# A change to a kernel

A Trainium2 kernel in Tile. Each change is traced through the code before it is run; then its result is given, and at the end why.

## The inputs

From the reference program:

~~~python
D_MODEL = 1024
BATCH = 1
SEQ = 1024
DEPTH = 1
M_HEADS = 4
M_QK = 128
M_V = 256
M_CHUNK = 128
A_HEADS = 8
A_DH = 64
A_DV = 2 * A_DH
Q_BLOCK = 128
ROPE_THETA = 10000.0
D_FF = 2816
CONV_W = 3
EPS = 1e-6
M_QK_W = M_HEADS * M_QK
M_V_W = M_HEADS * M_V
N_GATE = 4 * M_HEADS
A_QK_W = A_HEADS * 2 * A_DH
A_V_W = A_HEADS * A_DV
SPLITS = (M_QK_W, M_QK_W, M_V_W, M_V_W, N_GATE, A_QK_W, A_QK_W, A_V_W, D_MODEL, D_MODEL)
D_IN = sum(SPLITS)
kernel_name = "hybrid_mlstm_diffattn_convffn_encoder"
_first_inputs = setup_inputs
_narrow_inputs = setup_inputs
~~~

The reference program's inputs, by name, type and shape:

~~~text
x: float32 [1, 1024, 1024]
norm1: float32 [1, 1024]
w_in: float32 [1, 1024, 8208]
gate_bias: float32 [1, 16]
m_out_norm: float32 [1, 1024]
q_norm: float32 [1, 64]
k_norm: float32 [1, 64]
lam_q1: float32 [1, 64]
lam_k1: float32 [1, 64]
lam_q2: float32 [1, 64]
lam_k2: float32 [1, 64]
a_out_norm: float32 [1, 128]
p_a: float32 [1, 1024, 1024]
p_b: float32 [1, 1024, 1024]
w_o: float32 [1, 1024, 1024]
norm2: float32 [1, 1024]
w_up: float32 [1, 1024, 5632]
conv_w: float32 [1, 3, 1, 5632]
conv_b: float32 [1, 5632]
w_down: float32 [1, 2816, 1024]
~~~

## The kernel

This version passes the check below. Parts that the changes do not touch are left out, as marked.

~~~python
from contextlib import ExitStack
import numpy as np
import concourse.bass as bass
import concourse.tile as tile
from concourse import mybir
from concourse.masks import make_identity
from concourse._compat import with_exitstack
F32 = mybir.dt.float32
F32R = mybir.dt.float32r
AF = mybir.ActivationFunctionType
ALU = mybir.AluOpType
AX = mybir.AxisListType
PSUM = bass.MemoryType.PSUM
DRAM = bass.MemoryType.DRAM
P = 128
S = 1024
D = 1024
KT = D // P
NB = S // P
MH, MQK, MV = 4, 128, 256
AH, DH, DV = 8, 64, 128
DFF = 2816
NFF = DFF // P
EPS = 1e-6
LAM_INIT = 0.2
O_MQ, O_MK, O_MV, O_MO, O_MG = 0, 512, 1024, 2048, 3072
O_AQ, O_AK, O_AV, O_GA, O_GB = 3088, 4112, 5136, 6160, 7184
NEG = -1.0e30
def bc(ap, shape):
    return ap.broadcast_to(shape)
class Kern:
    def __init__(self, nc, tc, ctx, I):
        self.nc, self.tc, self.I = nc, tc, I
        self.wp = ctx.enter_context(tc.tile_pool(name="wp", bufs=1))
        self.cp = ctx.enter_context(tc.tile_pool(name="cp", bufs=1))
        self.dr = ctx.enter_context(tc.tile_pool(name="dr", bufs=1, space=DRAM))
        self.n = 0
    def nm(self, s):
        self.n += 1
        return f"{s}_{self.n}"
    def psum(self, ctx, small):
        self.pp = ctx.enter_context(self.tc.tile_pool(name=self.nm("pp"), bufs=1, space=PSUM))
        self.sm = small
    def big(self, dt=F32):
        return self.pp.tile([P, 1024], dt, tag="big", bufs=2, name=self.nm("big"))
    def small(self, dt=F32, tag="sm"):
        return self.pp.tile([P, 512], dt, tag=tag, bufs=self.sm[tag], name=self.nm(tag))
    def split(self, hi, lo, src, lo_eng=None):
        self.nc.scalar.copy(hi, src)
        (lo_eng or self.nc.vector).tensor_tensor(lo, src, hi.bitcast(F32), op=ALU.subtract)
    def wgran(self, loads, lo_eng=None):
        nc = self.nc
        raw = self.wp.tile([P, 1024], F32, tag="wraw", bufs=2, name=self.nm("wraw"))
        for view, src in loads:
            nc.sync.dma_start(view(raw), src)
        hi = self.wp.tile([P, 1024], F32R, tag="whi", bufs=3, name=self.nm("whi"))
        lo = self.wp.tile([P, 1024], F32R, tag="wlo", bufs=3, name=self.nm("wlo"))
        self.split(hi, lo, raw, lo_eng)
        return hi, lo
    def load_w(self, srcs, lo_eng=None):
        gr = []
        for g in range(2):
            loads, off = [], 0
            for s in srcs:
                n = s.shape[-1]
                loads.append((
                    lambda r, o=off, n=n: r.rearrange("p (k c) -> p k c", k=4)[:, :, o:o + n],
                    s[g * 512:(g + 1) * 512].rearrange("(k p) c -> p k c", p=P)))
                off += n
            hi, lo = self.wgran(loads, lo_eng)
            gr.append((hi.rearrange("p (k c) -> p k c", k=4), lo.rearrange("p (k c) -> p k c", k=4)))
        return lambda k: (gr[k // 4][0][:, k % 4], gr[k // 4][1][:, k % 4])
    def mm3(self, ps, a, b, start, stop):
        mm = self.nc.tensor.matmul
        mm(ps, a[0], b[0], start=start, stop=False)
        mm(ps, a[0], b[1], start=False, stop=False)
        mm(ps, a[1], b[0], start=False, stop=stop)
    def proj_cm(self, ps, w, c0, x, half):
        for _ in self.proj_cm_g(ps, w, c0, x, half):
            pass
    def proj_cm_g(self, ps, w, c0, x, half):
        t = slice(half * 512, half * 512 + 512)
        for k in range(KT):
            wh, wl = w(k)
            self.mm3(ps, (wh[:, c0:c0 + P], wl[:, c0:c0 + P]),
                     (x[0][k][:, t], x[1][k][:, t]), k == 0, k == KT - 1)
            if k % 2 == 1:
                yield
    def proj_tm(self, ps, w, x, blk):
        for _ in self.proj_tm_g(ps, w, x, blk):
            pass
    def proj_tm_g(self, ps, w, x, blk):
        t = slice(blk * P, blk * P + P)
        for k in range(KT):
            self.mm3(ps, (x[0][k][:, t], x[1][k][:, t]), w(k), k == 0, k == KT - 1)
            if k % 4 == 3:
                yield
def rstd_pow(K, out, ss, n, scr, width):
    K.nc.vector.tensor_scalar(scr, ss, 1.0 / n, EPS, op0=ALU.mult, op1=ALU.add)
    K.nc.gpsimd.tensor_tensor(out, scr, K.mhalf[:scr.shape[0], :width], op=ALU.pow)
def norm_transpose(K, xb, xT, gain, tmp, g4):
    nc = K.nc
    for half in range(2):
        xs = []
        for b4 in range(4):
            blk = half * 4 + b4
            x = xb(blk)
            ss = tmp.tile([P, 2], F32, tag="nss", bufs=4, name=K.nm("nss"))
            o = g4("nxs")
            nc.scalar.activation(o, x, AF.Square, accum_out=ss[:, 0:1])
            r = tmp.tile([P, 1], F32, tag="nr", bufs=4, name=K.nm("nr"))
            rstd_pow(K, r, ss[:, 0:1], D, ss[:, 1:2], 1)
            nc.vector.tensor_scalar(o, x, r, None, op0=ALU.mult)
            xs.append(o)
        for k in range(KT):
            ps = K.small()
            for b4 in range(4):
                nc.tensor.transpose(ps[:, b4 * P:(b4 + 1) * P], xs[b4][:, k * P:(k + 1) * P], K.ident)
            t = slice(half * 512, half * 512 + 512)
            nc.scalar.activation(xT[0][k][:, t], ps, AF.Copy, scale=gain[:, k:k + 1])
            nc.vector.scalar_tensor_tensor(xT[1][k][:, t], ps, gain[:, k:k + 1],
                                           xT[0][k][:, t].bitcast(F32), op0=ALU.mult, op1=ALU.subtract)
def mlstm(K, xn, gate_bias, ha_d):
    nc, tc, I = K.nc, K.tc, K.I
    w_in = I["w_in"][0]
    V, G, A, T = nc.vector, nc.gpsimd, nc.scalar, nc.tensor
    R = 36
    with tc.tile_pool(name="ml", bufs=1) as mp, ExitStack() as es:
        K.psum(es, {"sm": 4})
        def row(tag="rA", bufs=None):
            return mp.tile([R, 1024], F32, tag="r4", bufs=9, name=K.nm("row"))
        def c8(name):
            return mp.tile([R, 8], F32, tag=name, name=name)
        mom = K.cp.tile([P, 8], F32, tag="mom", name="mom")
        nc.sync.dma_start(mom, I["m_out_norm"][0].rearrange("(k p) -> p k", p=P))
        V.tensor_scalar(mom, mom, 0.5, None, op0=ALU.mult)
        graw = mp.tile([P, 8, 16], F32, tag="graw", name="graw")
        nc.sync.dma_start(graw, w_in[:, O_MG:O_MG + 16].rearrange("(k p) c -> p k c", p=P))
        gwh = K.wp.tile([P, 8, P], F32R, tag="whi", bufs=3, name="gwh")
        gwl = K.wp.tile([P, 8, P], F32R, tag="wlo", bufs=3, name="gwl")
        G.memset(gwh.bitcast(F32), 0.0)
        G.memset(gwl.bitcast(F32), 0.0)
        rb = mp.tile([R, 2], F32, tag="rb", name="rb")
        V.memset(rb, 0.0)
        for j, (src, dst) in enumerate(((0, 0), (8, 32), (4, 64), (12, 96))):
            A.copy(gwh[:, :, dst:dst + 4], graw[:, :, src:src + 4])
            V.tensor_tensor(gwl[:, :, dst:dst + 4], graw[:, :, src:src + 4],
                            gwh[:, :, dst:dst + 4].bitcast(F32), op=ALU.subtract)
            p0 = dst % 64
            nc.sync.dma_start(rb[p0:p0 + 4, j // 2:j // 2 + 1],
                              gate_bias[src:src + 4].rearrange("(p o) -> p o", o=1))
        gi, gf = row(), row()
        for half in range(2):
            ps = K.small()
            K.proj_cm(ps, lambda k: (gwh[:, k], gwl[:, k]), 0, xn, half)
            t = slice(half * 512, half * 512 + 512)
            A.activation(gi[:, t], ps[0:R], AF.Identity, bias=rb[:, 0:1])
            A.activation(gf[:, t], ps[64:64 + R], AF.Identity, bias=rb[:, 1:2])
        def ch(r):
            return r.rearrange("p (c l) -> p c l", l=P)
        FW, BW = slice(0, 4), slice(32, 36)
        rst, rneg = row(), row()
# ... lines 163 to 169 left out
        A.activation(e, e, AF.Exp, scale=-1.0)
        A.activation(e, e, AF.Ln, bias=1.0)
# ... lines 172 to 176 left out
        for t_ in (g, me, mn, mpv):
            G.memset(t_, 0.0)
        def scan(dst, a_, b_, rows, n, rev, op0, op1, init):
            s = slice(n - 1, None, -1) if rev else slice(0, n)
            V.tensor_tensor_scan(dst[rows, s], a_[rows, s], b_[rows, s], init, op0=op0, op1=op1)
# ... lines 182 to 199 left out
        def b8(t_):
            return bc(t_.rearrange("p (c o) -> p c o", o=1), [R, 8, P])
        nu = M
        V.tensor_tensor(ch(nu), ch(M), b8(mpv), op=ALU.max)
        u_d = K.dr.tile([R, 1024], F32, tag="u_d", name="u_d")
        iw_d = K.dr.tile([R, 1024], F32, tag="iw_d", name="iw_d")
        a1_d = K.dr.tile([R, 8], F32, tag="a1_d", name="a1_d")
# ... lines 207 to 213 left out
        V.tensor_tensor(e2, b, nu, op=ALU.add)
        A.activation(e2, e2, AF.Exp, scale=-1.0)
        V.tensor_tensor(ch(e1), ch(c), b8(gm), op=ALU.add)
        A.activation(e1, e1, AF.Exp)
        cols = []
        for nme, r_ in (("cT", c), ("e1T", e1), ("e2T", e2)):
            ps = K.small()
            for j in range(8):
                T.transpose(ps[:, j * R:(j + 1) * R], r_[:, j * P:(j + 1) * P], K.ident[:R, :R])
            t_ = mp.tile([P, 8, R], F32, tag=nme, name=nme)
            A.copy(t_.rearrange("p c r -> p (c r)"), ps[:, :8 * R])
            cols.append(t_)
        cT, e1T, e2T = cols
        a1b = mp.tile([P, 2, 32], F32, tag="a1b", name="a1b")
        for d in range(2):
            src = a1_d[32 * d:32 * d + 4, :].rearrange("r c -> (r c)").rearrange("(o n) -> o n", o=1)
            G.dma_start(a1b[:, d, :], bc(src, [P, 32]))
        def project(h):
            wqk = K.load_w([w_in[:, O_MQ + h * 128:O_MQ + h * 128 + 128], w_in[:, O_MK + h * 128:O_MK + h * 128 + 128]])
            qT = mp.tile([P, 1024], F32, tag="qT", bufs=2, name=K.nm("qT"))
            kT = mp.tile([P, 1024], F32, tag="kT", bufs=1, name=K.nm("kT"))
            for dst, c0, sc in ((qT, 0, 1.0), (kT, 128, MQK ** -0.5)):
                for half in range(2):
                    ps = K.small()
                    K.proj_cm(ps, wqk, c0, xn, half)
                    A.activation(dst[:, half * 512:half * 512 + 512], ps, AF.Copy, scale=sc)
            kt = mp.tile([P, 8, P], F32, tag="kt", bufs=2, name=K.nm("kt"))
            for half in range(2):
                ps = K.small()
                for j in range(4):
                    c_ = half * 4 + j
                    T.transpose(ps[:, j * P:(j + 1) * P], kT[:, c_ * P:(c_ + 1) * P], K.ident)
                A.copy(kt[:, half * 4:half * 4 + 4, :].rearrange("p c d -> p (c d)"), ps)
            wv = K.load_w([w_in[:, O_MV + h * MV:O_MV + (h + 1) * MV]])
            va = mp.tile([P, 8, MV + 1], F32, tag="va", bufs=2, name=K.nm("va"))
            G.memset(va[:, :, MV:MV + 1], 1.0)
            for bp in range(4):
                ps = K.small()
                for j in range(2):
                    K.proj_tm(ps[:, j * MV:(j + 1) * MV], wv, xn, bp * 2 + j)
                A.copy(va[:, bp * 2:bp * 2 + 2, 0:MV], ps.rearrange("p (j v) -> p j v", j=2))
            return qT, kT, kt, va
        def ogate(h):
            wo = K.load_w([w_in[:, O_MO + h * MV:O_MO + (h + 1) * MV]])
            t1 = mp.tile([P, 2, 1024], F32, tag="t1", bufs=1, name=K.nm("t1"))
            for cb in range(2):
                for half in range(2):
                    ps = K.small()
                    K.proj_cm(ps, wo, cb * P, xn, half)
                    A.activation(t1[:, cb, half * 512:half * 512 + 512], ps, AF.Tanh, scale=0.5)
            return t1
        def core(h, qT, kT, kt, va):
            st = K.big()
            for j in range(8):
                t = slice(j * P, (j + 1) * P)
                T.matmul(st[:, t], kT[:, t], qT[:, t], start=True, stop=True)
            dirs = []
            for d in range(2):
                rr = 32 * d + h
                pm = mp.tile([P, 1024], F32, tag="r4", bufs=9, name=K.nm("pm"))
# ... lines 274 to 281 left out
                qs = mp.tile([P, 1024], F32, tag="r4", bufs=9, name=K.nm("qs"))
                G.dma_start(qs, bc(iw_d[rr:rr + 1, :], [P, 1024]))
                G.tensor_tensor(qs, qT, qs, op=ALU.mult)
                kw = mp.tile([P, 8, P], F32, tag="r4", bufs=9, name=K.nm("kw"))
                V.tensor_tensor(kw, kt, bc(e1T[:, :, rr:rr + 1], [P, 8, P]), op=ALU.mult)
                dirs.append([pm, qs, kw, None])
            hs = mp.tile([P, 8, MV], F32, tag="hs", bufs=1, name=K.nm("hs"))
            for i in range(8):
                for d in range(2):
                    rr = 32 * d + h
                    pm, qs, kw, C = dirs[d]
                    j = i if d == 0 else 7 - i
                    t = slice(j * P, (j + 1) * P)
                    nps = K.small()
                    T.matmul(nps[:, :MV + 1], pm[:, t], va[:, j, :], start=True, stop=i == 0)
                    if i > 0:
                        T.matmul(nps[:, :MV + 1], qs[:, t], C, start=False, stop=True)
                    if i < 7:
                        kv = K.small()
                        T.matmul(kv[:, :MV + 1], kw[:, j, :], va[:, j, :], start=True, stop=True)
                        Cn = mp.tile([P, MV + 1], F32, tag="C", bufs=4, name=K.nm("C"))
                        if i == 0:
                            V.tensor_copy(Cn, kv[:, :MV + 1])
                        else:
                            V.scalar_tensor_tensor(Cn, C, a1b[:, d, h * 8 + j:h * 8 + j + 1], kv[:, :MV + 1],
                                                   op0=ALU.mult, op1=ALU.add)
                        dirs[d][3] = Cn
                    dn = mp.tile([P, 2], F32, tag="dn", bufs=4, name=K.nm("dn"))
# ... lines 310 to 317 left out
            ss = mp.tile([P, 16], F32, tag="mss", bufs=2, name=K.nm("mss"))
            junk = mp.tile([P, MV], F32, tag="mjunk", bufs=1, name=K.nm("mjunk"))
            for j in range(8):
                A.activation(junk, hs[:, j, :], AF.Square, accum_out=ss[:, j:j + 1])
            r8 = mp.tile([P, 8], F32, tag="mr8", bufs=2, name=K.nm("mr8"))
            rstd_pow(K, r8, ss[:, 0:8], MV, ss[:, 8:16], 8)
            for j in range(8):
                V.tensor_scalar(hs[:, j, :], hs[:, j, :], r8[:, j:j + 1], None, op0=ALU.mult)
            return hs
        def finish(h, hs, t1):
            for cb in range(2):
                for half in range(2):
                    t = slice(half * 512, half * 512 + 512)
                    ps = K.small()
                    for j in range(4):
                        T.transpose(ps[:, j * P:(j + 1) * P], hs[:, half * 4 + j, cb * P:(cb + 1) * P], K.ident)
                    V.tensor_scalar(t1[:, cb, t], t1[:, cb, t], 1.0, mom[:, 2 * h + cb:2 * h + cb + 1],
                                    op0=ALU.add, op1=ALU.mult)
                    V.tensor_tensor(t1[:, cb, t], t1[:, cb, t], ps, op=ALU.mult)
                nc.sync.dma_start(ha_d[(2 * h + cb) * P:(2 * h + cb + 1) * P, :], t1[:, cb, :])
        cur = project(0)
        for h in range(MH):
            hs = core(h, *cur)
            t1 = ogate(h)
            if h + 1 < MH:
                cur = project(h + 1)
            finish(h, hs, t1)
def attention(K, xn, hb_d, sig_d):
    nc, tc, I = K.nc, K.tc, K.I
    w_in = I["w_in"][0]
    V, G, A, T = nc.vector, nc.gpsimd, nc.scalar, nc.tensor
    with tc.tile_pool(name="at", bufs=1) as ap, ExitStack() as es:
        K.psum(es, {"pj": 1, "po": 1, "pt": 2})
        aon = ap.tile([P, 1], F32, tag="aon", name="aon")
        nc.sync.dma_start(aon, I["a_out_norm"][0].rearrange("(p o) -> p o", o=1))
        V.tensor_scalar(aon, aon, 1.0 - LAM_INIT, None, op0=ALU.mult)
        lq = ap.tile([P, 4, DH], F32, tag="gq", name="lq")
        for j, nme in enumerate(("lam_q1", "lam_k1", "lam_q2", "lam_k2")):
            nc.sync.dma_start(lq[:, j, :], bc(I[nme], [P, DH]))
        lam = ap.tile([P, 4], F32, tag="lam", name="lam")
# ... lines 358 to 363 left out
        cos = ap.tile([P, 8, 32], F32, tag="cos", name="cos")
        sin = ap.tile([P, 8, 2, 32], F32, tag="sin", name="sin")
        nc.sync.dma_start(cos, I["rope_cos"].rearrange("(b p) f -> p b f", p=P))
        nc.sync.dma_start(sin, I["rope_sin"].rearrange("(b p) (h f) -> p b h f", p=P, h=2))
        gq = ap.tile([P, 2, 2, DH], F32, tag="gq", name="gq")
        for c_ in range(2):
            nc.sync.dma_start(gq[:, 0, c_, :], bc(I["q_norm"], [P, DH]))
            nc.sync.dma_start(gq[:, 1, c_, :], bc(I["k_norm"], [P, DH]))
        V.tensor_scalar(gq[:, 0], gq[:, 0], DH ** -0.5, None, op0=ALU.mult)
        class Obj:
            pass
        def load_v(hp):
            o = Obj()
            o.w = K.load_w([w_in[:, O_AV + hp * 256:O_AV + hp * 256 + 256]], G)
            o.v = [(ap.tile([P, 8, DV], F32R, tag="vh", bufs=3, name=K.nm("vh")),
                    ap.tile([P, 8, DV], F32R, tag="vl", bufs=3, name=K.nm("vl"))) for _ in range(2)]
            return o
        def v_piece(o, bp):
            ps = K.small(tag="pj")
            for j in range(2):
                yield from K.proj_tm_g(ps[:, j * 256:(j + 1) * 256], o.w, xn, bp * 2 + j)
            p3 = ps.rearrange("p (j v) -> p j v", j=2)
            for hh in range(2):
                t = slice(bp * 2, bp * 2 + 2)
                K.split(o.v[hh][0][:, t, :], o.v[hh][1][:, t, :], p3[:, :, hh * DV:(hh + 1) * DV])
        def load_qk(h):
            o = Obj()
            o.w = K.load_w([w_in[:, O_AQ + h * 128:O_AQ + h * 128 + 128], w_in[:, O_AK + h * 128:O_AK + h * 128 + 128]], G)
            o.q, o.k, o.st = [], [], {}
            return o
        def qk_piece(o, bp):
            ps = K.small(tag="pj")
            for j in range(2):
                yield from K.proj_tm_g(ps[:, j * 256:(j + 1) * 256], o.w, xn, bp * 2 + j)
            raw = ap.tile([P, 512], F32, tag="raw", bufs=2, name=K.nm("raw"))
            A.copy(raw, ps)
            sq = ap.tile([P, 512], F32, tag="sq", bufs=1, name=K.nm("sq"))
            A.activation(sq, raw, AF.Square)
            G.tensor_tensor(raw.rearrange("p (b c) -> p b c", b=2), raw.rearrange("p (b c) -> p b c", b=2),
                            bc(gq.rearrange("p t c d -> p (t c d)").rearrange("p (o c) -> p o c", o=1), [P, 2, 256]),
                            op=ALU.mult)
            ss = ap.tile([P, 24], F32, tag="qss", bufs=2, name=K.nm("qss"))
            V.tensor_reduce(ss[:, 0:8], sq.rearrange("p (c d) -> p c d", d=DH), op=ALU.add, axis=AX.X)
            rstd_pow(K, ss[:, 16:24], ss[:, 0:8], DH, ss[:, 8:16], 8)
            r3 = raw.rearrange("p (c d) -> p c d", d=DH)
            V.tensor_tensor(r3, r3, bc(ss[:, 16:24].rearrange("p (c o) -> p c o", o=1), [P, 8, DH]), op=ALU.mult)
            m1 = ap.tile([P, 512], F32, tag="m1", bufs=1, name=K.nm("m1"))
            m2 = sq
            def v4(t_):
                return t_.rearrange("p (b g f) -> p b g f", b=2, g=8)
            def v5(t_):
                return t_.rearrange("p (b g h f) -> p b g h f", b=2, g=4, h=2)
            cb_ = cos[:, bp * 2:bp * 2 + 2].rearrange("p b (o f) -> p b o f", o=1)
            V.tensor_tensor(v4(m1), v4(raw), bc(cb_, [P, 2, 8, 32]), op=ALU.mult)
            for j in range(2):
                sb_ = sin[:, bp * 2 + j:bp * 2 + j + 1]
                G.tensor_tensor(v5(m2)[:, j], v5(raw)[:, j, :, ::-1, :], bc(sb_, [P, 4, 2, 32]), op=ALU.mult)
            V.tensor_tensor(m1, m1, m2, op=ALU.add)
            st = ap.tile([P, 2, 5, P], F32R, tag="st", bufs=2, name=K.nm("st"))
            x5 = m1.rearrange("p (b t c d) -> p b t c d", b=2, t=2, c=2)
            sg = st.rearrange("p b s (o d) -> p b (s o) d", d=DH)
            A.copy(sg[:, :, 0:4:3, :], x5[:, :, 0])
            V.tensor_tensor(sg[:, :, 1:3, :], x5[:, :, 0], sg[:, :, 0:4:3, :].bitcast(F32), op=ALU.subtract)
            for j in range(2):
                A.copy(sg[:, j, 4:8, :].rearrange("p (c o) d -> p c o d", o=2),
                       bc(x5[:, j, 1].rearrange("p c (o d) -> p c o d", o=1), [P, 2, 2, DH]))
            V.tensor_tensor(sg[:, :, 8:10, :], x5[:, :, 1], sg[:, :, 4:8:2, :].bitcast(F32), op=ALU.subtract)
            o.st[bp] = st
        def qk_turn(o, bp):
            st = o.st[bp]
            q_ = ap.tile([P, 2, 256], F32R, tag="qst", bufs=5, name=K.nm("qst"))
            if bp % 2 == 0:
                o.k.append(ap.tile([P, 3, 512], F32R, tag="kst", bufs=3, name=K.nm("kst")))
            ko = slice((bp % 2) * 256, (bp % 2) * 256 + 256)
            for s0, dst in ((0, q_[:, :, :]), (2, o.k[-1][:, 0:2, ko]), (4, o.k[-1][:, 2:3, ko])):
                n = 2 if s0 < 4 else 1
                pt = K.small(F32R, tag="pt")
                for s_ in range(n):
                    for j in range(2):
                        T.transpose(pt[:, s_ * 256 + j * P:s_ * 256 + (j + 1) * P], st[:, j, s0 + s_, :], K.identr)
                A.copy(dst, pt[:, :n * 256].rearrange("p (s t) -> p s t", s=n))
            o.q.append(q_)
        def soft(o, st, j):
            t = slice(j * P, (j + 1) * P)
            if j == 0:
                st.inv = ap.tile([P, 8], F32, tag="inv", bufs=3, name=K.nm("inv"))
            sm = ap.tile([P, 8], F32, tag="smx", bufs=3, name=K.nm("smx"))
            pt = []
            for c_ in range(2):
                sp = K.big()
                hr = slice(c_ * DH, c_ * DH + DH)
                for half in range(2):
                    out = sp[:, half * 512:half * 512 + 512]
                    T.matmul(out, o.q[st.qp][:, c_, t], o.k[half][:, c_, :], start=True, stop=False)
                    T.matmul(out, o.q[st.qp][hr, c_, t], o.k[half][hr, 2, :], start=False, stop=True)
                V.tensor_reduce(sm[:, c_:c_ + 1], sp, op=ALU.max, axis=AX.X, negate=True)
                p_ = ap.tile([P, 1024], F32, tag=f"p{c_}", bufs=3 - 2 * c_, name=K.nm("p"))
                A.activation(p_, sp, AF.Exp, bias=sm[:, c_:c_ + 1], accum_out=sm[:, 2 + c_:3 + c_])
                pt.append(p_)
            V.reciprocal(sm[:, 4:6], sm[:, 2:4])
            V.tensor_copy(st.inv[:, j:j + 1], sm[:, 4:5])
            V.scalar_tensor_tensor(sm[:, 6:7], sm[:, 5:6], lam[:, 2:3], sm[:, 2:3], op0=ALU.mult, op1=ALU.mult)
            V.scalar_tensor_tensor(pt[0], pt[1], sm[:, 6:7], pt[0], op0=ALU.mult, op1=ALU.add)
            st.w.append(pt[0])
        def step(h, qp):
            st = Obj()
            st.h, st.qp, st.w = h, qp, []
            st.inv = None
            return st
        po_t = K.small(tag="po")
        def av(st, hook):
# ... lines 475 to 478 left out
            def turn(kp):
                pt = K.small(tag="pt")
                for kk in range(2):
                    for j in range(2):
                        kb = kp * 2 + kk
                        T.transpose(pt[:, kk * 256 + j * P:kk * 256 + (j + 1) * P], st.w[j][:, kb * P:(kb + 1) * P], K.ident)
                wh = ap.tile([P, 512], F32R, tag="wTh", bufs=3, name=K.nm("wTh"))
                wl = ap.tile([P, 512], F32R, tag="wTl", bufs=3, name=K.nm("wTl"))
                K.split(wh, wl, pt)
                wT.append((wh, wl))
# ... lines 489 to 501 left out
            st.og = ap.tile([P, 256], F32, tag="og", bufs=2, name=K.nm("og"))
            st.osq = ap.tile([P, 256], F32, tag="osq", bufs=1, name=K.nm("osq"))
# ... lines 504 to 506 left out
        def tail1(st):
            po, inv = st.po, st.inv
            for j in range(2):
                T.matmul(po[:, j:j + 1], st.osq[:, j * P:(j + 1) * P], K.ones[:, 0:1], start=True, stop=True)
            V.tensor_tensor(inv[:, 2:4], inv[:, 0:2], inv[:, 0:2], op=ALU.mult)
            V.tensor_tensor(inv[:, 4:6], po[:, 0:2], inv[:, 2:4], op=ALU.mult)
            rstd_pow(K, inv[:, 2:4], inv[:, 4:6], DV, inv[:, 6:8], 2)
            V.tensor_tensor(inv[:, 2:4], inv[:, 2:4], inv[:, 0:2], op=ALU.mult)
            st.dg = []
            for j in range(2):
                dg = ap.tile([P, P], F32, tag="dg", bufs=2, name=K.nm("dg"))
                V.tensor_scalar(dg, K.ident, inv[:, 2 + j:3 + j], None, op0=ALU.mult)
                st.dg.append(dg)
        def tail2(st):
            po = st.po
            for j in range(2):
                T.matmul(po[:, j * P:(j + 1) * P], K.ones, st.dg[j], start=True, stop=True)
            V.tensor_tensor(st.og, st.og, po, op=ALU.mult)
            nc.sync.dma_start(hb_d[st.h * DV:(st.h + 1) * DV, st.qp * 256:st.qp * 256 + 256], st.og)
        gst = {}
        def gate_w(gg):
            if gg not in gst:
                off = (O_GA, O_GB)[gg // 4] + (gg % 4) * 256
                gst[gg] = K.load_w([w_in[:, off:off + 256]], G)
        def gate_piece(n):
            m, half = (n // 2) % 8, n % 2
            gidx = n // 16
            gate_w(n // 4)
            if n >= 16 and n % 4 == 2 and n < 28:
                gate_w(n // 4 + 1)
            ps = K.small(tag="pj")
            yield from K.proj_cm_g(ps, gst[n // 4], (m % 2) * P, xn, half)
            tg = ap.tile([P, 512], F32, tag="tg", bufs=1, name=K.nm("tg"))
            A.activation(tg, ps, AF.Tanh, scale=0.5)
            nc.sync.dma_start(sig_d[gidx][m * P:(m + 1) * P, half * 512:half * 512 + 512], tg)
        print("free", tile.free_sbuf_bytes_per_partition(tc))
        def run(g):
            for _ in g:
                pass
        def both(g1, g2):
            live = [g1, g2]
            while live:
                for g in list(live):
                    if next(g, live) is live:
                        live.remove(g)
        on = vn = None
        ng = 0
        def gates_n(n):
            nonlocal ng
            for _ in range(n):
                if ng < 32:
                    ng += 1
                    yield from gate_piece(ng - 1)
        def is_v(h):
            return h % 2 == 1 and h + 1 < AH
        def filler(h, n):
            nonlocal on, vn
            if n == 1 and h + 1 < AH:
                on = load_qk(h + 1)
            if n == 5 and h + 1 < AH:
                if is_v(h + 1):
                    vn = load_v((h + 2) // 2)
                else:
                    gate_w(ng // 4)
            if 2 <= n < 6:
                if h + 1 == AH:
                    yield from gates_n(2)
                else:
                    yield from qk_piece(on, n - 2)
                return
            hv, m = (h, n + 2) if n < 2 else (h + 1, n - 6)
            if is_v(hv):
                yield from v_piece(vn, m)
            else:
                yield from gates_n(2 if hv >= AH - 1 else 1)
        o = load_qk(0)
        for bp in range(4):
            run(qk_piece(o, bp))
            if bp:
                qk_turn(o, bp - 1)
        vo = load_v(0)
        run(v_piece(vo, 0))
        qk_turn(o, 3)
        steps = [step(i // 4, i % 4) for i in range(AH * 4)]
        soft(o, steps[0], 0)
        for bp in range(1, 4):
            run(v_piece(vo, bp))
        gate_w(0)
        run(gates_n(2))
        soft(o, steps[0], 1)
        for i in range(AH * 4):
            h, qp = i // 4, i % 4
            cur = steps[i]
            nxt = steps[i + 1] if i + 1 < len(steps) else None
            cur.v = vo.v[h % 2]
            if qp < 3:
                soft(o, nxt, 0)
# ... lines 604 to 612 left out
            else:
# ... lines 614 to 620 left out
                run(filler(h, 7))
                if on is not None:
                    soft(on, nxt, 1)
            if qp == 3:
                o, on = on, None
                if h % 2 == 1:
                    vo = vn
        tail2(steps[-1])
        run(gates_n(32))
        print("free at", tile.free_sbuf_bytes_per_partition(tc))
def merge_ffn(K, ha_d, hb_d, sig_d, out):
    nc, tc, I = K.nc, K.tc, K.I
    V, G, A, T = nc.vector, nc.gpsimd, nc.scalar, nc.tensor
    with tc.tile_pool(name="mf", bufs=1) as fp, ExitStack() as es:
        K.psum(es, {"sm": 4})
        def g4(name, dt=F32):
            return fp.tile([P, 1024], dt, tag="g4", bufs=43, name=K.nm(name))
        def h2(name):
            return [g4(name + "h", F32R) for _ in range(KT)], [g4(name + "l", F32R) for _ in range(KT)]
        def load_h(src, name):
            h = h2(name)
            for k in range(KT):
                raw = g4("hraw")
                nc.sync.dma_start(raw, src[k * P:(k + 1) * P, :])
                K.split(h[0][k], h[1][k], raw)
            return h
        ya = [None] * KT
        y = None
        for gidx, (src, pname) in enumerate(((ha_d, "p_a"), (hb_d, "p_b"))):
# ... lines 650 to 676 left out
        for half in range(2):
# ... lines 678 to 686 left out
        g2 = fp.tile([P, KT], F32, tag="g2", name="g2")
        nc.sync.dma_start(g2, I["norm2"][0].rearrange("(k p) -> p k", p=P))
        xn = h2("xn2")
        norm_transpose(K, lambda blk: acc[blk], xn, g2, fp, g4)
        ffn(K, fp, g4, acc, xn, out)
def ffn(K, fp, g4, acc, xn, out):
    nc, tc, I = K.nc, K.tc, K.I
    V, G, A, T = nc.vector, nc.gpsimd, nc.scalar, nc.tensor
    w_up, w_dn = I["w_up"][0], I["w_down"][0]
    cw = fp.tile([P, 3, 44], F32, tag="cw", name="cw")
    cb = fp.tile([P, 44], F32, tag="cb", name="cb")
    for t in range(3):
        nc.sync.dma_start(cw[:, t, :], I["conv_w"][0][t, 0].rearrange("(k p) -> p k", p=P))
    nc.sync.dma_start(cb, I["conv_b"][0].rearrange("(k p) -> p k", p=P))
    def conv(j, w, c0):
        u = K.big()
        for half in range(2):
            K.proj_cm(u[:, half * 512:half * 512 + 512], w, c0, xn, half)
        c = g4("cv")
        A.activation(c, u, AF.Identity, bias=cb[:, j:j + 1], scale=cw[:, 1, j:j + 1])
        V.scalar_tensor_tensor(c[:, 1:], u[:, :1023], cw[:, 0, j:j + 1], c[:, 1:], op0=ALU.mult, op1=ALU.add)
        V.scalar_tensor_tensor(c[:, :1023], u[:, 1:], cw[:, 2, j:j + 1], c[:, :1023], op0=ALU.mult, op1=ALU.add)
        return c
    def up(j):
        w = K.load_w([w_up[:, j * P:(j + 1) * P], w_up[:, DFF + j * P:DFF + (j + 1) * P]])
        g = conv(NFF + j, w, P)
        A.activation(g, g, AF.Gelu_apprx_tanh)
        a = conv(j, w, 0)
        V.tensor_tensor(a, a, g, op=ALU.mult)
        hh = g4("fhh", F32R)
        hl = g4("fhl", F32R)
        K.split(hh, hl, a)
        return hh, hl
# ... lines 720 to 740 left out
def encoder_block(ctx, tc, I, out):
    nc = tc.nc
    K = Kern(nc, tc, ctx, I)
    K.ident = K.cp.tile([P, P], F32, tag="ident", name="ident")
    make_identity(nc, K.ident)
    K.identr = K.cp.tile([P, P], F32R, tag="identr", name="identr")
    nc.scalar.copy(K.identr, K.ident)
    K.ones = K.cp.tile([P, P], F32, tag="ones", name="ones")
    nc.vector.memset(K.ones, 1.0)
    K.mhalf = K.cp.tile([P, 8], F32, tag="mhalf", name="mhalf")
    nc.vector.memset(K.mhalf, -0.5)
    g1 = K.cp.tile([P, KT], F32, tag="g1", name="g1")
    nc.sync.dma_start(g1, I["norm1"][0].rearrange("(k p) -> p k", p=P))
    ha_d = K.dr.tile([D, S], F32, tag="ha_d", name="ha_d")
    hb_d = K.dr.tile([D, S], F32, tag="hb_d", name="hb_d")
    sig_d = [K.dr.tile([D, S], F32, tag=f"sig{i}", name=f"sig{i}") for i in range(2)]
    xv = I["x"][0]
    stop = I.get("_stop")
    with tc.tile_pool(name="xp", bufs=1) as xp:
        xn = [[xp.tile([P, 1024], F32R, tag=f"xn{i}_{k}", name=f"xn{i}_{k}") for k in range(KT)] for i in range(2)]
        with tc.tile_pool(name="p0", bufs=1) as p0, ExitStack() as es:
            K.psum(es, {"sm": 4})
            def load_x(blk):
                t = p0.tile([P, 1024], F32, tag="x", bufs=4, name=K.nm("x"))
                nc.sync.dma_start(t, xv[blk * P:(blk + 1) * P, :])
                return t
            norm_transpose(K, load_x, xn, g1, p0, lambda n: p0.tile([P, 1024], F32, tag="nxs", bufs=4, name=K.nm(n)))
        mlstm(K, xn, I["gate_bias"][0], ha_d)
        if stop == "mlstm":
            nc.sync.dma_start(out, ha_d)
            return
        attention(K, xn, hb_d, sig_d)
        if stop == "attn":
            nc.sync.dma_start(out, hb_d)
            return
    merge_ffn(K, ha_d, hb_d, sig_d, out)
_INS = ["x", "norm1", "w_in", "gate_bias", "m_out_norm", "q_norm", "k_norm", "lam_q1", "lam_k1", "lam_q2",
        "lam_k2", "a_out_norm", "p_a", "p_b", "w_o", "norm2", "w_up", "conv_w", "conv_b", "w_down"]
def rope_const():
    pos = np.arange(S, dtype=np.float32)
    inv = np.float32(10000.0) ** (-np.arange(0, DH, 2, dtype=np.float32) / np.float32(DH))
    ang = pos[:, None] * inv[None, :].astype(np.float32)
    cos, sin = np.cos(ang).astype(np.float32), np.sin(ang).astype(np.float32)
    return cos, np.ascontiguousarray(np.concatenate([-sin, sin], axis=1))
def kernel(**inputs):
# ... lines 786 to 788 left out
    arrays, I = {}, {}
    data = {n: np.ascontiguousarray(inputs[n]) for n in _INS}
    data["rope_cos"], data["rope_sin"] = rope_const()
    for name, a in data.items():
        arrays[f"in_{name}_dram"] = a
        I[name] = nc.dram_tensor(f"in_{name}_dram", a.shape, mybir.dt.from_np(a.dtype), kind="ExternalInput").ap()
    out = nc.dram_tensor("out_dram", (1, S, D), F32, kind="ExternalOutput").ap()
# ... lines 796 to 800 left out
~~~

## The check

Each version is built for the chip and then run in the instruction-level simulator with its race detector on. The run must end, and the outputs must be finite and agree with the reference within bounds. A version can fail by a data race, a semaphore race, a deadlock, NaN or inf, wrong values, a read of memory that it has not written, or a refusal by the build. The simulator fills memory that was never written with NaN and refuses most reads of bytes that still belong to an earlier tile. Tile gives a tile its slot at its first write; tiles of one tag take their slots in the order in which the code first writes them, while other ready work may be reordered; a deadlock over slots is found when the kernel is built.

## Change 1, to the kernel above

~~~diff
--- before.py
+++ after.py
@@ -26,6 +26,7 @@
 O_MQ, O_MK, O_MV, O_MO, O_MG = 0, 512, 1024, 2048, 3072
 O_AQ, O_AK, O_AV, O_GA, O_GB = 3088, 4112, 5136, 6160, 7184
 NEG = -1.0e30
+MG = 6
 def bc(ap, shape):
     return ap.broadcast_to(shape)
 class Kern:
@@ -35,14 +36,16 @@
         self.cp = ctx.enter_context(tc.tile_pool(name="cp", bufs=1))
         self.dr = ctx.enter_context(tc.tile_pool(name="dr", bufs=1, space=DRAM))
         self.n = 0
+        self.gst, self.ng = {}, 0
     def nm(self, s):
         self.n += 1
         return f"{s}_{self.n}"
-    def psum(self, ctx, small):
+    def psum(self, ctx, small, nbig=2):
+        self.nbig = nbig
         self.pp = ctx.enter_context(self.tc.tile_pool(name=self.nm("pp"), bufs=1, space=PSUM))
         self.sm = small
     def big(self, dt=F32):
-        return self.pp.tile([P, 1024], dt, tag="big", bufs=2, name=self.nm("big"))
+        return self.pp.tile([P, 1024], dt, tag="big", bufs=self.nbig, name=self.nm("big"))
     def small(self, dt=F32, tag="sm"):
         return self.pp.tile([P, 512], dt, tag=tag, bufs=self.sm[tag], name=self.nm(tag))
     def split(self, hi, lo, src, lo_eng=None):
@@ -95,6 +98,25 @@
             self.mm3(ps, (x[0][k][:, t], x[1][k][:, t]), w(k), k == 0, k == KT - 1)
             if k % 4 == 3:
                 yield
+    def gate_w(self, gg):
+        if gg not in self.gst and gg < 8:
+            off = (O_GA, O_GB)[gg // 4] + (gg % 4) * 256
+            self.gst[gg] = self.load_w([self.I["w_in"][0][:, off:off + 256]], self.nc.gpsimd)
+    def gates(self, count, pool, ahead=False):
+        for _ in range(count):
+            n = self.ng
+            if n >= 32:
+                return
+            self.ng += 1
+            m, half, gidx = (n // 2) % 8, n % 2, n // 16
+            self.gate_w(n // 4)
+            if ahead and n % 4 == 2:
+                self.gate_w(n // 4 + 1)
+            ps = self.small(tag="pj")
+            yield from self.proj_cm_g(ps, self.gst[n // 4], (m % 2) * P, self.xn, half)
+            tg = pool.tile([P, 512], F32, tag="tg", bufs=1, name=self.nm("tg"))
+            self.nc.scalar.activation(tg, ps, AF.Tanh, scale=0.5)
+            self.nc.sync.dma_start(self.sig_d[gidx][m * P:(m + 1) * P, half * 512:half * 512 + 512], tg)
 def rstd_pow(K, out, ss, n, scr, width):
     K.nc.vector.tensor_scalar(scr, ss, 1.0 / n, EPS, op0=ALU.mult, op1=ALU.add)
     K.nc.gpsimd.tensor_tensor(out, scr, K.mhalf[:scr.shape[0], :width], op=ALU.pow)
@@ -105,10 +127,10 @@
         for b4 in range(4):
             blk = half * 4 + b4
             x = xb(blk)
-            ss = tmp.tile([P, 2], F32, tag="nss", bufs=4, name=K.nm("nss"))
+            ss = tmp.tile([P, 2], F32, tag="nss", bufs=8, name=K.nm("nss"))
             o = g4("nxs")
             nc.scalar.activation(o, x, AF.Square, accum_out=ss[:, 0:1])
-            r = tmp.tile([P, 1], F32, tag="nr", bufs=4, name=K.nm("nr"))
+            r = tmp.tile([P, 1], F32, tag="nr", bufs=8, name=K.nm("nr"))
             rstd_pow(K, r, ss[:, 0:1], D, ss[:, 1:2], 1)
             nc.vector.tensor_scalar(o, x, r, None, op0=ALU.mult)
             xs.append(o)
@@ -126,7 +148,7 @@
     V, G, A, T = nc.vector, nc.gpsimd, nc.scalar, nc.tensor
     R = 36
     with tc.tile_pool(name="ml", bufs=1) as mp, ExitStack() as es:
-        K.psum(es, {"sm": 4})
+        K.psum(es, {"pj": 2, "cr": 4}, 1)
         def row(tag="rA", bufs=None):
             return mp.tile([R, 1024], F32, tag="r4", bufs=9, name=K.nm("row"))
         def c8(name):
@@ -134,6 +156,32 @@
         mom = K.cp.tile([P, 8], F32, tag="mom", name="mom")
         nc.sync.dma_start(mom, I["m_out_norm"][0].rearrange("(k p) -> p k", p=P))
         V.tensor_scalar(mom, mom, 0.5, None, op0=ALU.mult)
+        def project(h):
+            wqk = K.load_w([w_in[:, O_MQ + h * 128:O_MQ + h * 128 + 128], w_in[:, O_MK + h * 128:O_MK + h * 128 + 128]])
+            qT = mp.tile([P, 1024], F32, tag="qT", bufs=2, name=K.nm("qT"))
+            kT = mp.tile([P, 1024], F32, tag="kT", bufs=1, name=K.nm("kT"))
+            for dst, c0, sc in ((qT, 0, 1.0), (kT, 128, MQK ** -0.5)):
+                for half in range(2):
+                    ps = K.small(tag="pj")
+                    K.proj_cm(ps, wqk, c0, xn, half)
+                    A.activation(dst[:, half * 512:half * 512 + 512], ps, AF.Copy, scale=sc)
+            kt = mp.tile([P, 8, P], F32, tag="kt", bufs=2, name=K.nm("kt"))
+            for half in range(2):
+                ps = K.small(tag="cr")
+                for j in range(4):
+                    c_ = half * 4 + j
+                    T.transpose(ps[:, j * P:(j + 1) * P], kT[:, c_ * P:(c_ + 1) * P], K.ident)
+                A.copy(kt[:, half * 4:half * 4 + 4, :].rearrange("p c d -> p (c d)"), ps)
+            wv = K.load_w([w_in[:, O_MV + h * MV:O_MV + (h + 1) * MV]])
+            va = mp.tile([P, 8, MV + 1], F32, tag="va", bufs=2, name=K.nm("va"))
+            G.memset(va[:, :, MV:MV + 1], 1.0)
+            for bp in range(4):
+                ps = K.small(tag="pj")
+                for j in range(2):
+                    K.proj_tm(ps[:, j * MV:(j + 1) * MV], wv, xn, bp * 2 + j)
+                A.copy(va[:, bp * 2:bp * 2 + 2, 0:MV], ps.rearrange("p (j v) -> p j v", j=2))
+            return qT, kT, kt, va
+        cur = project(0)
         graw = mp.tile([P, 8, 16], F32, tag="graw", name="graw")
         nc.sync.dma_start(graw, w_in[:, O_MG:O_MG + 16].rearrange("(k p) c -> p k c", p=P))
         gwh = K.wp.tile([P, 8, P], F32R, tag="whi", bufs=3, name="gwh")
@@ -151,7 +199,7 @@
                               gate_bias[src:src + 4].rearrange("(p o) -> p o", o=1))
         gi, gf = row(), row()
         for half in range(2):
-            ps = K.small()
+            ps = K.small(tag="pj")
             K.proj_cm(ps, lambda k: (gwh[:, k], gwl[:, k]), 0, xn, half)
             t = slice(half * 512, half * 512 + 512)
             A.activation(gi[:, t], ps[0:R], AF.Identity, bias=rb[:, 0:1])
@@ -217,7 +265,7 @@
         A.activation(e1, e1, AF.Exp)
         cols = []
         for nme, r_ in (("cT", c), ("e1T", e1), ("e2T", e2)):
-            ps = K.small()
+            ps = K.small(tag="cr")
             for j in range(8):
                 T.transpose(ps[:, j * R:(j + 1) * R], r_[:, j * P:(j + 1) * P], K.ident[:R, :R])
             t_ = mp.tile([P, 8, R], F32, tag=nme, name=nme)
@@ -228,37 +276,12 @@
         for d in range(2):
             src = a1_d[32 * d:32 * d + 4, :].rearrange("r c -> (r c)").rearrange("(o n) -> o n", o=1)
             G.dma_start(a1b[:, d, :], bc(src, [P, 32]))
-        def project(h):
-            wqk = K.load_w([w_in[:, O_MQ + h * 128:O_MQ + h * 128 + 128], w_in[:, O_MK + h * 128:O_MK + h * 128 + 128]])
-            qT = mp.tile([P, 1024], F32, tag="qT", bufs=2, name=K.nm("qT"))
-            kT = mp.tile([P, 1024], F32, tag="kT", bufs=1, name=K.nm("kT"))
-            for dst, c0, sc in ((qT, 0, 1.0), (kT, 128, MQK ** -0.5)):
-                for half in range(2):
-                    ps = K.small()
-                    K.proj_cm(ps, wqk, c0, xn, half)
-                    A.activation(dst[:, half * 512:half * 512 + 512], ps, AF.Copy, scale=sc)
-            kt = mp.tile([P, 8, P], F32, tag="kt", bufs=2, name=K.nm("kt"))
-            for half in range(2):
-                ps = K.small()
-                for j in range(4):
-                    c_ = half * 4 + j
-                    T.transpose(ps[:, j * P:(j + 1) * P], kT[:, c_ * P:(c_ + 1) * P], K.ident)
-                A.copy(kt[:, half * 4:half * 4 + 4, :].rearrange("p c d -> p (c d)"), ps)
-            wv = K.load_w([w_in[:, O_MV + h * MV:O_MV + (h + 1) * MV]])
-            va = mp.tile([P, 8, MV + 1], F32, tag="va", bufs=2, name=K.nm("va"))
-            G.memset(va[:, :, MV:MV + 1], 1.0)
-            for bp in range(4):
-                ps = K.small()
-                for j in range(2):
-                    K.proj_tm(ps[:, j * MV:(j + 1) * MV], wv, xn, bp * 2 + j)
-                A.copy(va[:, bp * 2:bp * 2 + 2, 0:MV], ps.rearrange("p (j v) -> p j v", j=2))
-            return qT, kT, kt, va
         def ogate(h):
             wo = K.load_w([w_in[:, O_MO + h * MV:O_MO + (h + 1) * MV]])
             t1 = mp.tile([P, 2, 1024], F32, tag="t1", bufs=1, name=K.nm("t1"))
             for cb in range(2):
                 for half in range(2):
-                    ps = K.small()
+                    ps = K.small(tag="pj")
                     K.proj_cm(ps, wo, cb * P, xn, half)
                     A.activation(t1[:, cb, half * 512:half * 512 + 512], ps, AF.Tanh, scale=0.5)
             return t1
@@ -292,12 +315,12 @@
                     pm, qs, kw, C = dirs[d]
                     j = i if d == 0 else 7 - i
                     t = slice(j * P, (j + 1) * P)
-                    nps = K.small()
+                    nps = K.small(tag="cr")
                     T.matmul(nps[:, :MV + 1], pm[:, t], va[:, j, :], start=True, stop=i == 0)
                     if i > 0:
                         T.matmul(nps[:, :MV + 1], qs[:, t], C, start=False, stop=True)
                     if i < 7:
-                        kv = K.small()
+                        kv = K.small(tag="cr")
                         T.matmul(kv[:, :MV + 1], kw[:, j, :], va[:, j, :], start=True, stop=True)
                         Cn = mp.tile([P, MV + 1], F32, tag="C", bufs=4, name=K.nm("C"))
                         if i == 0:
@@ -328,21 +351,23 @@
             for cb in range(2):
                 for half in range(2):
                     t = slice(half * 512, half * 512 + 512)
-                    ps = K.small()
+                    ps = K.small(tag="cr")
                     for j in range(4):
                         T.transpose(ps[:, j * P:(j + 1) * P], hs[:, half * 4 + j, cb * P:(cb + 1) * P], K.ident)
                     V.tensor_scalar(t1[:, cb, t], t1[:, cb, t], 1.0, mom[:, 2 * h + cb:2 * h + cb + 1],
                                     op0=ALU.add, op1=ALU.mult)
                     V.tensor_tensor(t1[:, cb, t], t1[:, cb, t], ps, op=ALU.mult)
                 nc.sync.dma_start(ha_d[(2 * h + cb) * P:(2 * h + cb + 1) * P, :], t1[:, cb, :])
-        cur = project(0)
         for h in range(MH):
             hs = core(h, *cur)
             t1 = ogate(h)
             if h + 1 < MH:
                 cur = project(h + 1)
+            else:
+                for _ in K.gates(MG, mp, True):
+                    pass
             finish(h, hs, t1)
-def attention(K, xn, hb_d, sig_d):
+def attention(K, xn, hb_d):
     nc, tc, I = K.nc, K.tc, K.I
     w_in = I["w_in"][0]
     V, G, A, T = nc.vector, nc.gpsimd, nc.scalar, nc.tensor
@@ -372,6 +397,19 @@
         V.tensor_scalar(gq[:, 0], gq[:, 0], DH ** -0.5, None, op0=ALU.mult)
         class Obj:
             pass
+        pend = []
+        QD, TD = 3, 2
+        def later(n, f):
+            pend.append([n, f])
+        def tick():
+            for p in list(pend):
+                p[0] -= 1
+                if p[0] <= 0:
+                    pend.remove(p)
+                    p[1]()
+        def flush():
+            while pend:
+                tick()
         def load_v(hp):
             o = Obj()
             o.w = K.load_w([w_in[:, O_AV + hp * 256:O_AV + hp * 256 + 256]], G)
@@ -405,6 +443,8 @@
             ss = ap.tile([P, 24], F32, tag="qss", bufs=2, name=K.nm("qss"))
             V.tensor_reduce(ss[:, 0:8], sq.rearrange("p (c d) -> p c d", d=DH), op=ALU.add, axis=AX.X)
             rstd_pow(K, ss[:, 16:24], ss[:, 0:8], DH, ss[:, 8:16], 8)
+            later(QD, lambda: qk_rope(o, bp, raw, sq, ss))
+        def qk_rope(o, bp, raw, sq, ss):
             r3 = raw.rearrange("p (c d) -> p c d", d=DH)
             V.tensor_tensor(r3, r3, bc(ss[:, 16:24].rearrange("p (c o) -> p c o", o=1), [P, 8, DH]), op=ALU.mult)
             m1 = ap.tile([P, 512], F32, tag="m1", bufs=1, name=K.nm("m1"))
@@ -430,6 +470,8 @@
             V.tensor_tensor(sg[:, :, 8:10, :], x5[:, :, 1], sg[:, :, 4:8:2, :].bitcast(F32), op=ALU.subtract)
             o.st[bp] = st
         def qk_turn(o, bp):
+            if bp not in o.st:
+                flush()
             st = o.st[bp]
             q_ = ap.tile([P, 2, 256], F32R, tag="qst", bufs=5, name=K.nm("qst"))
             if bp % 2 == 0:
@@ -511,6 +553,9 @@
             V.tensor_tensor(inv[:, 2:4], inv[:, 0:2], inv[:, 0:2], op=ALU.mult)
             V.tensor_tensor(inv[:, 4:6], po[:, 0:2], inv[:, 2:4], op=ALU.mult)
             rstd_pow(K, inv[:, 2:4], inv[:, 4:6], DV, inv[:, 6:8], 2)
+            later(TD, lambda: tail1b(st))
+        def tail1b(st):
+            inv = st.inv
             V.tensor_tensor(inv[:, 2:4], inv[:, 2:4], inv[:, 0:2], op=ALU.mult)
             st.dg = []
             for j in range(2):
@@ -518,45 +563,25 @@
                 V.tensor_scalar(dg, K.ident, inv[:, 2 + j:3 + j], None, op0=ALU.mult)
                 st.dg.append(dg)
         def tail2(st):
+            if not hasattr(st, "dg"):
+                flush()
             po = st.po
             for j in range(2):
                 T.matmul(po[:, j * P:(j + 1) * P], K.ones, st.dg[j], start=True, stop=True)
             V.tensor_tensor(st.og, st.og, po, op=ALU.mult)
             nc.sync.dma_start(hb_d[st.h * DV:(st.h + 1) * DV, st.qp * 256:st.qp * 256 + 256], st.og)
-        gst = {}
-        def gate_w(gg):
-            if gg not in gst:
-                off = (O_GA, O_GB)[gg // 4] + (gg % 4) * 256
-                gst[gg] = K.load_w([w_in[:, off:off + 256]], G)
-        def gate_piece(n):
-            m, half = (n // 2) % 8, n % 2
-            gidx = n // 16
-            gate_w(n // 4)
-            if n >= 16 and n % 4 == 2 and n < 28:
-                gate_w(n // 4 + 1)
-            ps = K.small(tag="pj")
-            yield from K.proj_cm_g(ps, gst[n // 4], (m % 2) * P, xn, half)
-            tg = ap.tile([P, 512], F32, tag="tg", bufs=1, name=K.nm("tg"))
-            A.activation(tg, ps, AF.Tanh, scale=0.5)
-            nc.sync.dma_start(sig_d[gidx][m * P:(m + 1) * P, half * 512:half * 512 + 512], tg)
-        print("free", tile.free_sbuf_bytes_per_partition(tc))
         def run(g):
             for _ in g:
-                pass
+                tick()
         def both(g1, g2):
             live = [g1, g2]
             while live:
                 for g in list(live):
                     if next(g, live) is live:
                         live.remove(g)
+                    elif g is g2:
+                        tick()
         on = vn = None
-        ng = 0
-        def gates_n(n):
-            nonlocal ng
-            for _ in range(n):
-                if ng < 32:
-                    ng += 1
-                    yield from gate_piece(ng - 1)
         def is_v(h):
             return h % 2 == 1 and h + 1 < AH
         def filler(h, n):
@@ -567,10 +592,10 @@
                 if is_v(h + 1):
                     vn = load_v((h + 2) // 2)
                 else:
-                    gate_w(ng // 4)
+                    K.gate_w(K.ng // 4)
             if 2 <= n < 6:
                 if h + 1 == AH:
-                    yield from gates_n(2)
+                    yield from K.gates(3, ap, True)
                 else:
                     yield from qk_piece(on, n - 2)
                 return
@@ -578,7 +603,7 @@
             if is_v(hv):
                 yield from v_piece(vn, m)
             else:
-                yield from gates_n(2 if hv >= AH - 1 else 1)
+                yield from K.gates(3 if hv >= AH - 1 else 1, ap, hv >= AH - 1)
         o = load_qk(0)
         for bp in range(4):
             run(qk_piece(o, bp))
@@ -591,8 +616,7 @@
         soft(o, steps[0], 0)
         for bp in range(1, 4):
             run(v_piece(vo, bp))
-        gate_w(0)
-        run(gates_n(2))
+        run(K.gates(2, ap))
         soft(o, steps[0], 1)
         for i in range(AH * 4):
             h, qp = i // 4, i % 4
@@ -626,7 +650,7 @@
                 if h % 2 == 1:
                     vo = vn
         tail2(steps[-1])
-        run(gates_n(32))
+        run(K.gates(32, ap, True))
         print("free at", tile.free_sbuf_bytes_per_partition(tc))
 def merge_ffn(K, ha_d, hb_d, sig_d, out):
     nc, tc, I = K.nc, K.tc, K.I
@@ -757,19 +781,20 @@
     xv = I["x"][0]
     stop = I.get("_stop")
     with tc.tile_pool(name="xp", bufs=1) as xp:
-        xn = [[xp.tile([P, 1024], F32R, tag=f"xn{i}_{k}", name=f"xn{i}_{k}") for k in range(KT)] for i in range(2)]
+        K.sig_d = sig_d
+        K.xn = xn = [[xp.tile([P, 1024], F32R, tag=f"xn{i}_{k}", name=f"xn{i}_{k}") for k in range(KT)] for i in range(2)]
         with tc.tile_pool(name="p0", bufs=1) as p0, ExitStack() as es:
             K.psum(es, {"sm": 4})
             def load_x(blk):
-                t = p0.tile([P, 1024], F32, tag="x", bufs=4, name=K.nm("x"))
+                t = p0.tile([P, 1024], F32, tag="x", bufs=8, name=K.nm("x"))
                 nc.sync.dma_start(t, xv[blk * P:(blk + 1) * P, :])
                 return t
-            norm_transpose(K, load_x, xn, g1, p0, lambda n: p0.tile([P, 1024], F32, tag="nxs", bufs=4, name=K.nm(n)))
+            norm_transpose(K, load_x, xn, g1, p0, lambda n: p0.tile([P, 1024], F32, tag="nxs", bufs=8, name=K.nm(n)))
         mlstm(K, xn, I["gate_bias"][0], ha_d)
         if stop == "mlstm":
             nc.sync.dma_start(out, ha_d)
             return
-        attention(K, xn, hb_d, sig_d)
+        attention(K, xn, hb_d)
         if stop == "attn":
             nc.sync.dma_start(out, hb_d)
             return
~~~

### Trace

1. The diff in order.
 - `MG = 6`, with `gst` and `ng` now kept on `Kern`.
 - `psum` takes `nbig`, and `big` uses it for tag `big`.
 - `gate_w`/`gates` become methods. They touch `whi`/`wlo` (3 slots each), `wraw` (2), PSUM `pj`, SBUF `tg` and DRAM `sig_d`.
 - `norm_transpose`: `nss` and `nr` go from 4 to 8 slots.
 - mlstm PSUM becomes `pj` 2, `cr` 4, `big` 1. `project` and `project(0)` move before the gate weights. `small()` calls gain tags. The last head runs `K.gates(MG, mp, True)`.
 - attention: `pend`/`later`/`tick`/`flush`; `qk_rope` is split from `qk_piece`, and `tail1b` from `tail1`. The local gate functions go, and the fillers use `K.gates`.
 - encoder_block sets `K.sig_d` and `K.xn`; `x` and `nxs` get 8 slots.

2. PSUM. A `big` tile is 4 KiB per partition, 2 banks; a `small` tile is 1 bank. mlstm: 1·2 + 2 + 4 = 8. attention: 2·2 + 1 + 1 + 2 = 8. The Trainium skill's PSUM page gives 8 banks per partition, so both fill it exactly. Each printed `small` call in mlstm names `pj` or `cr`. Parts of `core` are left out and are not judged.

3. SBUF. p0 gains 8 tiles of 4 KiB: 64 (`xn`) + 32 (`wp`) + 64 (p0) is about 162 KiB with constants, below the roughly 208 KiB of the SBUF page. In merge_ffn the printed sum is near the limit: `g4` 43·4096 = 176128, `wp` 32768, constants 1536 + 96 = 1632, `nss`/`nr` 16·32 = 512, `g2`/`cw`/`cb` 32 + 544 + 192 = 768; in all 211808 of about 212,800 bytes. Growth is 256 bytes. Lines of merge_ffn are left out, so the total is not complete; the printed part fits.

4. The moved `project(0)`. It reads `xn`, written by `norm_transpose`, and `w_in`. Granules on `whi` run wqk0, wqk1, wv0, wv1, `gwh`. wv1 takes the slot of wqk0, whose last readers are the `kT` projections, emitted before wv is loaded. `gwh` takes the slot of wqk1, also finished with. This order can advance. `cur` is carried into `hs = core(h, *cur)`, where `e1T` and the rest are already made.

5. The single `big` slot in mlstm: `core` takes one `st = K.big()` per head. The next head's first write waits for this head's readers, which do not need the next head. No cycle appears in the printed lines.

6. Deferred rope. `qk_piece` yields twice per `proj_tm_g`, 4 times in all. Piece 0 registers with count 3 after its last yield; `run` ticks during piece 1, so `qk_rope` for piece 0 is emitted at piece 1's third yield, before piece 1's `sq` (1 slot) is written. `m2 = sq` therefore still belongs to piece 0. `qk_turn(o, bp - 1)` then finds `o.st`. For piece 3, the four yields of `v_piece(vo, 0)` serve. The lambda closes over one generator's own locals, so late binding takes no other piece's values. `tail2` closes a missing `dg` with `flush()`. Parts of the step loop are left out.

7. Gates in mlstm, `MG = 6`, `ahead=True`. n=0: `gate_w(0)` loads two granules, a0 and a1. n=1 reads them. n=2: `n % 4 == 2` loads `gate_w(1)`, granules b0 and b1. n=2 and n=3 read a0, a1 and finish with them. n=4 and n=5 read b0, b1. Can b1 block this? After ogate's w0 and w1, the order is a0, a1, b0, b1; b1 needs a0's slot, freed after n=3, and n=3 does not need b1. It advances. At the end `ng = 6`, and group 1 still has n=6 and n=7 to serve.

8. Who frees b0 and b1? `gst[1]` stays on `K`, its tiles in `wp`, which outlives mlstm. `proj_cm_g` reads `gr[k // 4]` for k = 0..7, so n=6 and n=7 each read both granules. Those pieces are emitted only by `run(K.gates(2, ap))` in attention, after `load_qk(0)`, four `qk_piece`, `load_v(0)` and four `v_piece`. Until then b0 and b1 hold 2 of the 3 slots of `whi`, and likewise of `wlo`.

9. attention's first trips against that. `load_qk(0)` makes two granules, q0 and q1, by `tag="whi", bufs=3`. q0 takes the third slot. q1's first write, `self.nc.scalar.copy(hi, src)`, needs a slot from b0, b1 or q0.
 - b0 and b1 go free only after the matmuls of n=6 and n=7.
 - q0 goes free only after the last `qk_piece`, because each of the four pieces reads q0 at k=0..3. Every piece also reads q1 at k=4..7, so piece 0 cannot finish without q1.

10. Could the scheduler bring n=6 and n=7 forward? Their output is `self.small(tag="pj")`, and attention's `pj` has one slot. Tiles of one tag are first written in code order: qk pieces 0 to 3, v pieces 0 to 3, then gates n=6 and n=7. qk piece 0 holds the slot until its `A.copy(raw, ps)`, which needs the whole projection and so q1. The cycle is: q1 waits for b0 or b1, those wait for gates 6 and 7, those wait for `pj`, and `pj` waits for qk piece 0, which waits for q1. `ahead` plays no part in attention here, and no line of the prelude before `run(K.gates(2, ap))` releases `gst[1]`.

11. Contrast with the passing code, to test the count of 3. There `gate_w(0)` was loaded after all the `v_piece` calls; pieces 0, 1 ran at once and 2, 3 in `filler(0, 0)` and `filler(0, 1)`. `load_qk(1)` came just before piece 3, which did not need it, so the group was released before `qk_piece` needed its second granule. The constant 3 fits that alignment.

12. Later alignment, briefly. Had the start advanced, `ng` would be 8 after the prelude; `filler(0, 0)` would load group 2 for n=8, and `filler(0, 1)` would emit n=9 after `load_qk(1)`. Group 2 would still owe n=10 and n=11 through head 0's qk pieces: the same cycle again.

13. Ranking. The cycle of step 10 follows from slot counts and code order, so no schedule avoids it, and slot deadlocks are found when the kernel is built. No data fault is reached before it, and space and banks close in the printed lines. The forecast is a deadlock over the `whi`/`wlo` slots, held by gate group 1 as it passes from mlstm into attention.

Verdict before the run: it deadlocks (chance of passing: 4 in 100).

### Result

The version deadlocked.

~~~text
DeadlockException: Deadlock detected!
Tile whi_545_3676 (needed by I-3678, InstTensorCopy from kernel.py::52) is waiting for a slot of tag 'whi' of pool 'wp' (bufs=3); all of that tag's slots are held by whi_522_3479, whi_525_3485, whi_542_3669.
Tile wraw_586_4007 (needed by I-4008, InstDMACopy from kernel.py::58) is waiting for a slot of tag 'wraw' of pool 'wp' (bufs=2); all of that tag's slots are held by wraw_544_3673, wraw_583_4001.
Tile pj_551_3738 (needed by I-3739, InstMatmult from kernel.py::78) is waiting for a slot of tag 'pj' of pool 'pp_539' (bufs=1); all of that tag's slots are held by pj_547_3680.
If the tiles on a line above must be live at the same time, raise bufs= for their tag or give some of them another tag.
  line 821, in kernel: with tile.TileContext(nc) as tc:
~~~

## Trying a fix

Steps 8 to 10 found it: `whi_522` and `whi_525` are gate group 1, `whi_542` and `whi_545` are `load_qk(0)`'s granules, and `pj_547` is piece 0. Step 12's second cycle must go too, so mlstm must end on a whole group without loading another.

~~~diff
--- before.py
+++ after.py
@@ -27,5 +27,5 @@
 O_AQ, O_AK, O_AV, O_GA, O_GB = 3088, 4112, 5136, 6160, 7184
 NEG = -1.0e30
-MG = 6
+MG = 8
 def bc(ap, shape):
     return ap.broadcast_to(shape)
@@ -365,5 +365,5 @@
                 cur = project(h + 1)
             else:
-                for _ in K.gates(MG, mp, True):
+                for _ in K.gates(MG, mp):
                     pass
             finish(h, hs, t1)
~~~

Pieces 0 to 7 use up groups 0 and 1 inside mlstm; without `ahead`, n=6 loads no group 2. The prelude then runs n=8, 9 and head 0's first two fillers n=10, 11, the passing alignment. Later groups close in step; head 6 starts its last fillers at n=24, where loading ahead has room. The remaining risk is a second fault behind this one, in the deferred rope and tail or in left-out lines of the step loop. Chance of passing: 82 in 100.

The patched version passed the check.

The pass confirms that both hunks together break the cycle (neither was tested alone, and the patched version was not run on a chip). It cures the fault. It gives up group 1's early load at n=2 and the planned 6, now 8. The proposal's "must end on a whole group" is too strong: from the code, finishing n=6 and n=7 before `load_qk(0)`, keeping the later `run(K.gates(2, ap))`, would also do.

## Why change 1 failed

The deciding rule comes from the stated check and the message: a slot frees only after all readers of its tile, and tiles of one tag take slots in code order. Before the change, mlstm ran no gates: group 0 was first loaded after the prelude's q/k and v pieces, and the prelude's two pieces with those of `filler(0, 0)` and `filler(0, 1)` used up the whole group.

On a chip. The build stops while the instructions are being ordered, so no program exists and nothing reaches a chip.

The trace in hindsight. The forecast was right. Steps 8 to 10 decided it and hold: the message shows the same holders. The `wraw` wait was not foreseen, but it is a consequence.

Step 12 named a second cycle through group 2 at `ng` 8 (not run). The patched version lacks it: `ng` is 8 on leaving mlstm, 10 after the prelude and 12 after `filler(0, 1)`, so no group is half used when head 0's q/k pieces come. Steps 2, 3, 5 and 6 touch left-out lines and say so, or claim only the printed part. The counts at `filler(0, 0)` and `filler(0, 1)`, and the n=24 named for head 6 in the try, assume that each head calls its fillers 0 to 7 once and in order; most of those calls stand in left-out lines.

To carry over. When work that takes slots of a shared tag is moved, check that the last reader of at least one tile that holds a slot does not wait, directly or through another tag's slot, for the tile that needs a slot. Count prefetched tiles as held too.
